# A change to a kernel

A Trainium2 kernel in raw Bass. Each change is traced through the code before it is run; then its result is given, and at the end why.

## The inputs

From the reference program:

~~~python
D_MODEL = 1024
BATCH = 1
SEQ = 256
DEPTH = 1
HEAD_DIM = 64
N_HEADS_MIX = 8
BRANCH_WIDTH = N_HEADS_MIX * HEAD_DIM
N_BRANCHES = 3
IDX_HEADS = 16
IDX_DIM = 64
TOPK_MAX = 256
Q_BLOCK = 128
D_FF = 4 * D_MODEL
LN_EPS = 1e-5
DEEPNORM_ALPHA = (2.0 * DEPTH) ** 0.25
DEEPNORM_BETA = (8.0 * DEPTH) ** -0.25
FORGET_BIAS_MEAN = 3.0
IN_SIZES = (
    BRANCH_WIDTH, BRANCH_WIDTH, BRANCH_WIDTH,
    IDX_HEADS * IDX_DIM, IDX_DIM, IDX_HEADS,
    BRANCH_WIDTH, BRANCH_WIDTH, BRANCH_WIDTH,
    N_HEADS_MIX,
    BRANCH_WIDTH, BRANCH_WIDTH, BRANCH_WIDTH,
    N_BRANCHES * D_MODEL,
)
V_SECTIONS = (2, 8, 12)
IN_COLS = sum(IN_SIZES)
CHUNK = 64
EPS = 1e-6
HG_HEADS = 8
HG_DK = 128
HG_DV = D_MODEL // HG_HEADS
HG_WIDTH_K = HG_HEADS * HG_DK
HG_WIDTH_V = HG_HEADS * HG_DV
GDN_QK_HEADS = 8
GDN_V_HEADS = 16
GDN_DK = 128
GDN_DV = 128
GDN_WIDTH_K = GDN_QK_HEADS * GDN_DK
GDN_WIDTH_V = GDN_V_HEADS * GDN_DV
CONV_K = 4
D_FF_2 = 2816
IN_WIDTH = sum(IN_SIZES_2)
def setup_inputs(seed=0):
    out = dict(first_inputs(seed))
    for name, value in second_inputs(seed + 1).items():
        if name != "x":
            out[name + "_2"] = value
    return out
def setup_inputs(seed=0):
    import zlib
    import numpy as np
    out = dict(_drawn_inputs(seed))
    spreads = {}
    factors = {'b_forget': 59.528,
     'hgrn_lb_logits_2': 3.314,
     'hgrn_out_norm_2': 4.25,
     'gdn_out_norm_2': 3.673,
     'ffn2_norm_2': 3.152}
    for name, (base, spread) in spreads.items():
        noise = np.random.default_rng([zlib.crc32(name.encode()), seed]).standard_normal(out[name].shape)
        drawn = base * np.exp(spread * noise) if base else spread * noise
        out[name] = __import__('jax').numpy.asarray(drawn.astype(out[name].dtype))
    for name, factor in factors.items():
        out[name] = (out[name] * factor).astype(out[name].dtype)
    return out
~~~

## The kernel

This version passes the check below. Parts that the changes do not touch are left out, as marked.

~~~python
from contextlib import ExitStack
import concourse.bass as bass
from concourse import mybir
ALU = mybir.AluOpType
ACT = mybir.ActivationFunctionType
AX_X = mybir.AxisListType.X
F32 = mybir.dt.float32
F32R = mybir.dt.float32r
I32 = mybir.dt.int32
ds = bass.ds
P = 128
T = 256
# ... lines 13 to 25 left out
CHUNK = KT * CW
RING = 3
# ... lines 28 to 37 left out
GH = 8
# ... lines 39 to 65 left out
def emit(nc, ctx, a, out):
    def sb(name, shape, dt=F32):
        return ctx.enter_context(nc.sbuf_tensor(name, shape, dt))
    def sem(name):
        return ctx.enter_context(nc.semaphore(name))
    w_raw = sb("w_raw", [P, RING, CHUNK])
    w_hi = sb("w_hi", [P, RING, CHUNK], F32R)
    w_lo = sb("w_lo", [P, RING, CHUNK], F32R)
    xa = sb("xa", [P, 2, KT, T], F32R)
    xa_hi, xa_lo = xa[:, 0, :, :], xa[:, 1, :, :]
# ... lines 76 to 78 left out
    ident = sb("ident", [P, P])
# ... lines 80 to 83 left out
    lmask, lmask_t = masks[:, 0, :, :], masks[:, 1, :, :]
# ... lines 85 to 87 left out
    arena = sb("arena", [P, ARENA])
# ... lines 89 to 197 left out
    G = ctx.enter_context(nc.psum_tensor("G", [P, 2, 512], F32))
    M = ctx.enter_context(nc.psum_tensor("M", [P, 6, 512], F32))
# ... lines 200 to 231 left out
    hi_ready = sem("hi_ready")
    lo_ready = sem("lo_ready")
# ... lines 234 to 266 left out
    f_ready, lnf_ready, dd_ready, lev_exp, wl_ready, lev_done, sc_used, tok_done, tok_ready = (
        sem(n) for n in ("f_ready", "lnf_ready", "dd_ready", "lev_exp", "wl_ready", "lev_done", "sc_used", "tok_done",
                         "tok_ready"))
# ... lines 270 to 307 left out
    def _(sp):
        def slot_free(c):
            if isinstance(c, int) and c < RING:
                return
            sp.wait_ge(lo_ready, c - RING + 1)
# ... lines 313 to 318 left out
        def load_two(c, slot, w, col0, col1):
            slot_free(c)
            sp.dma_start(cols(w_raw, slot)[:, :, 0:P], w[:, :, ds(col0, P)]).then_inc(w_loaded[slot], 16)
            sp.dma_start(cols(w_raw, slot)[:, :, P:CW], w[:, :, ds(col1, P)]).then_inc(w_loaded[slot], 16)
        def load_tok(c, slot, part, h):
            slot_free(c)
            k = slice(4 * part, 4 * part + 4)
            for at, col in ((0, O_HI), (P, O_HG)):
                sp.dma_start(rows4(w_raw, slot)[:, :, at:at + P], w_in2[:, k, ds(col + h * P, P)]).then_inc(w_loaded[slot], 16)
            sp.dma_start(rows4(w_raw, slot)[:, :, T:2 * T], w_in2[:, k, ds(O_GZ + h * CW, CW)]).then_inc(w_loaded[slot], 16)
        def load_rows(c, slot, w, k):
            slot_free(c)
            for j in range(2):
                sp.dma_start(rows2(w_raw, slot)[:, j:j + 1, :], w[:, ds(k + j, 1), :]).then_inc(w_loaded[slot], 16)
# ... lines 333 to 348 left out
        c0 = FIRST["pairs"]
# ... lines 350 to 354 left out
        c0 = FIRST["branch"]
# ... lines 356 to 379 left out
        c0 = FIRST["ff"]
# ... lines 381 to 409 left out
        c0 = FIRST["heads"]
# ... lines 411 to 440 left out
    def _(pool):
# ... lines 442 to 445 left out
        def settle():
            pool.wait_ge(built, b[0])
# ... lines 448 to 499 left out
    def _(act):
        def settle():
            nc.scalar.drain()
        def split(base, i=0, step=0):
# ... lines 504 to 506 left out
            act.wait_ge(w_loaded[slot], loads(base) + i * (loads(base + step) - loads(base)))
            if base >= RING:
                act.wait_ge(gemm_done, c - RING + 1)
            if isinstance(c, int) and c == 0:
                nc.scalar.activation(small_cols(w_hi), small_cols(w_raw), ACT.Copy).then_inc(hi_ready, 1)
            else:
                nc.scalar.activation(w_hi[:, slot, :], w_raw[:, slot, :], ACT.Copy).then_inc(hi_ready, 1)
        def split_half(c, h):
# ... lines 515 to 517 left out
            part = slice(CHUNK // 2 * h, CHUNK // 2 * (h + 1))
            ins = nc.scalar.activation(w_hi[:, slot, part], w_raw[:, slot, part], ACT.Copy)
            if h == 1:
                ins.then_inc(hi_ready, 1)
        def x_hi(n):
            for i in range(TT):
                for h in range(2):
                    act.wait_ge(xt_done, 4 * n + 2 * i + h + 1)
                    nc.scalar.activation(xa_hi[:, 4 * h:4 * h + 4, P * i:P * i + P], x_half(i, h), ACT.Copy).then_inc(xh_ready, 1)
# ... lines 527 to 545 left out
        def gate_copy(c, bank, tile):
            act.wait_ge(gemm_done, c + 1)
            nc.scalar.activation(gates[:, ds(tile, 2), :].rearrange("p n t -> p (n t)"), G[:, bank, :],
                                 ACT.Copy).then_inc(evac[bank], 1)
# ... lines 550 to 555 left out
        c0 = FIRST["pairs"]
# ... lines 557 to 563 left out
        def pt_copy(n, bank, dst, p):
            act.wait_ge(pt_done[n], p + 1)
            nc.scalar.activation(dst, M[:, bank:bank + 2, 0:3 * P], ACT.Copy).then_inc(pt_ready[n], 1)
        def o_hi(n, bank, p):
            act.wait_ge(o_done[n], p + 1)
            nc.scalar.activation(xb_hi[:, ds(4 * n + p, 1), :].rearrange("p k t -> p (k t)"),
                                 M[:, bank, 0:T], ACT.Copy).then_inc(oh_ready[n], 1)
# ... lines 571 to 594 left out
        c0 = FIRST["branch"]
        with act.Fori(0, 2) as half:
# ... lines 597 to 601 left out
            nc.scalar.activation(xa_hi[:, ds(half * 4, 4), :].rearrange("p k t -> p (k t)"), mrg,
                                 ACT.Copy, scale=0.5).then_inc(mh_ready, 1)
        log_exp_set()
        c0 = FIRST["wout"]
# ... lines 606 to 623 left out
        def ff_relu(c, n):
            act.wait_ge(gemm_done, c + 1)
            nc.scalar.activation(ffr[:, 0, :], G[:, n, :], ACT.Relu).then_inc(ffr_ready, 1)
# ... lines 627 to 631 left out
        c0 = FIRST["ff"]
# ... lines 633 to 665 left out
        def ffn(c0, h0):
            def hidden(c, i, step, n, k, tile, last=False):
                if last:
                    act.wait_ge(gemm_done, c + 1)
                    nc.scalar.activation(ffn_s[:, n, :], G[:, n, 0:T], ACT.Silu).then_inc(ffr_ready, 1)
# ... lines 671 to 675 left out
                split(c + RING, i, step)
# ... lines 677 to 700 left out
        c0 = FIRST["ffn1"]
# ... lines 702 to 720 left out
        c0 = FIRST["heads"]
        def head(i, gemm, main):
# ... lines 723 to 725 left out
            def act_split(base):
                split(base, i, 6)
            def chunk_done(j):
                act.wait_ge(gemm_done, c0 + j + 1 + i * 6)
            def raw_copy(j):
# ... lines 731 to 733 left out
                nc.scalar.activation(raw[:, 2 * j:2 * j + 2, 4:4 + T], G[:, 1 - j, :].rearrange("p (n t) -> p n t", n=2),
# ... lines 735 to 753 left out
            def z_copy(l):
                if not main:
                    return
                act.wait_ge(zz_done, l + (i - 1) * 6)
                if l == LEVELS - 1:
                    nc.scalar.activation(halved(zi.rearrange("p i e c -> p (i e c)"), l, 0), packed(M[:, 3, 0:T], l),
                                         ACT.Copy).then_inc(zc_ready, 1)
                    return
                for e in range(2):
                    rows = slice(HD * e, HD * e + HD)
                    ins = nc.scalar.activation(zd[rows, :, e, :],
                                               M[rows, 3, 0:T].rearrange("p (i e c) -> p i e c", i=TT, e=2)[:, :, e, :], ACT.Copy)
                ins.then_inc(zc_ready, 1)
# ... lines 767 to 776 left out
            def o_hi(n, k0, k1):
                if n == 1:
                    act.wait_ge(gemm_done, FIRST["yh"])
                act.wait_ge(hfin, k1)
                nc.scalar.activation(xa_hi[:, k0:k1, :], o_h[:, k0:k1, :], ACT.Copy).then_inc(ohh_ready, 1)
            def y_copy(l):
                if not main:
                    return
                act.wait_ge(yt_done, l + 1 + (i - 1) * 6)
                if l == 0:
                    nc.scalar.activation(yc.rearrange("p i c -> p (i c)"), M[:, 5, 0:T], ACT.Copy).then_inc(yy_ready, 1)
                elif l < LEVELS - 2:
                    nc.scalar.activation(halved(yc.rearrange("p i c -> p (i c)"), l, 1), halved(M[:, 5, 0:T], l, 1),
                                         ACT.Copy).then_inc(yy_ready, 1)
                else:
                    nc.scalar.activation(yi.rearrange("p i e c -> p (i e c)"), M[:, 5, :], ACT.Copy).then_inc(yy_ready, 1)
            def token_rstd(out_, o, total, rstd, scale):
                n = o.shape[1]
                for x in range(n):
                    nc.scalar.activation(out_[:, x, :], o[:, x, :], ACT.Square, scale=scale, accum_out=total[:, x:x + 1])
                settle()
# ... lines 798 to 808 stand in the diff
                act_split(c0 + 5 + RING - 6)
            if main:
                compact(1)
                z_copy(2)
                y_copy(1)
# ... lines 814 to 819 left out
            z_copy(3)
            y_copy(2)
            first_tap(0)
            split_j(0)
            if not gemm:
                o_hi(2, 4, GH - 1)
                split_half(FIRST["yh"] + 2, 1)
            compact(3)
            z_copy(4)
            y_copy(3)
# ... lines 830 to 834 left out
            z_copy(5)
            y_copy(4)
# ... lines 837 to 842 left out
            z_copy(6)
            y_copy(5)
# ... lines 845 to 850 left out
            if gemm:
# ... lines 852 to 854 left out
                nc.scalar.activation(hq, G[:, 1, 0:T], ACT.Silu)
            log_exp_set()
            if gemm:
                settle()
                nc.scalar.activation(eh, G[:, 1, T:2 * T], ACT.Exp, scale=-1.0).then_inc(evac[1], 1)
# ... lines 860 to 870 left out
            if not gemm:
                act.wait_ge(hss_done, GH)
                nc.scalar.activation(xa_hi[:, GH - 1, :], M[:, 1, T:2 * T], ACT.Copy, scale=vec[:, V_HN:V_HN + 1]
# ... lines 874 to 886 left out
            if gemm:
# ... lines 888 to 892 left out
                nc.scalar.activation(gates2[:, ds(i, 1), :, :].rearrange("p n b t -> p (n b t)"), G[:, 0, :], ACT.Copy
# ... lines 894 to 917 left out
        with act.Fori(1, GH) as i:
            head(i, True, True)
        head(GH, False, True)
        for c in range(FIRST["yh"] + 2, FIRST["wout2"] - 4):
            split(c + RING)
        for u in range(4):
            act.wait_ge(ym_ready, 2 * u + 2)
            nc.scalar.activation(xa_hi[:, 2 * u:2 * u + 2, :], o_h[:, 2 * u:2 * u + 2, :], ACT.Copy).then_inc(ymh_ready, 1)
            split(FIRST["wout2"] - 4 + u + RING)
        c0 = FIRST["wout2"]
# ... lines 928 to 940 left out
    def _(dve):
        v = nc.vector
        def settle():
            v.drain()
        def low_of(dst, src, hi):
            return v.tensor_tensor(dst, src, hi.bitcast(F32), ALU.subtract)
        def w_low(base, i=0, step=0):
            slot, c = base % RING, base + i * step
            if isinstance(c, int) and c >= CHUNKS:
# ... lines 950 to 959 stand in the diff
            for i in range(TT):
                dve.wait_ge(xh_ready, 4 * n + 2 * i + h + 1)
                low_of(xa_lo[:, 4 * h:4 * h + 4, P * i:P * i + P], x_half(i, h),
                       xa_hi[:, 4 * h:4 * h + 4, P * i:P * i + P]).then_inc(xl_ready, 1)
        def x_low(n):
# ... lines 965 to 967 left out
        dve.wait_ge(hi_ready, 1)
        low_of(small_cols(w_lo), small_cols(w_raw), small_cols(w_hi)).then_inc(lo_ready, 1)
        def qi_copy(u):
# ... lines 971 to 974 left out
            v.tensor_copy(qi_t[:, u % 2, :], G[:, c % 2, :]).then_inc(evac[c % 2], 1)
# ... lines 976 to 978 left out
        v.tensor_copy(ki_t, G[:, 0, 0:T])
        v.tensor_copy(wi_t[0:SMALL, :], G[0:SMALL, 0, T:2 * T]).then_inc(evac[0], 1)
# ... lines 981 to 1003 left out
        def va_copy(u):
            c = FIRST["va"] + u
            dve.wait_ge(gemm_done, c + 1)
            v.tensor_copy(va[:, :, CW * u:CW * u + CW], G[:, c % 2, :].rearrange("p (i c) -> p i c", i=TT)
# ... lines 1008 to 1045 left out
        c0 = FIRST["pairs"]
        w_low(13)
        def pair_copy(j, p, q_t, k_t):
            dve.wait_ge(gemm_done, c0 + j + 1 + p * 6)
            bank = (c0 + j) % 2
            v.tensor_scalar(q_t, G[:, bank, 0:T], HD ** -0.5, None, ALU.mult)
            v.tensor_copy(k_t, G[:, bank, T:2 * T]).then_inc(evac[bank], 1)
# ... lines 1053 to 1064 left out
        def o_low(n, bank, p):
            dve.wait_ge(oh_ready[n], p + 1)
            low_of(xb_lo[:, ds(4 * n + p, 1), :].rearrange("p k t -> p (k t)"), M[:, bank, 0:T],
# ... lines 1068 to 1072 left out
        with dve.Fori(0, PAIRS) as p:
# ... lines 1074 to 1099 left out
            v.tensor_copy(vfs, G[:, (c0 + 3) % 2, :].rearrange("p (i c) -> p i c", i=TT)).then_inc(evac[(c0 + 3) % 2], 1)
# ... lines 1101 to 1119 left out
        c0 = FIRST["branch"]
        with dve.Fori(0, 2) as half:
# ... lines 1122 to 1139 left out
            v.scalar_tensor_tensor(out=xa_lo[:, ds(half * 4, 4), :].rearrange("p k t -> p (k t)"), in0=mrg, scalar=0.5,
                                   in1=xa_hi[:, ds(half * 4, 4), :].rearrange("p k t -> p (k t)").bitcast(F32),
# ... lines 1142 to 1185 left out
        c0 = FIRST["wout"]
# ... lines 1187 to 1201 left out
        v.tensor_tensor(lb1, vec[:, V_LB0:V_LB0 + GH], vec[:, V_LB1:V_LB1 + GH], ALU.subtract).then_inc(vec_ready, 1)
# ... lines 1203 to 1221 left out
        c0 = FIRST["ff"]
# ... lines 1223 to 1255 left out
        def ffn(c0, h0):
            def hidden(c, i, step, n, tile, k, last=False):
                if last:
                    dve.sem_inc(ffn_step, 1)
                    dve.wait_ge(ffr_ready, k + 3 - H_FFN1)
                    v.tensor_tensor(ffn_h[:, n, :], ffn_s[:, n, :], G[:, n, T:2 * T], ALU.mult).then_inc(ffn_step, 1)
                    v.drain().then_inc(evac[n], 1)
                else:
                    dve.wait_ge(gemm_done, c + 1 + i * step)
# ... lines 1265 to 1271 left out
                low_of(xb_lo[:, tile, :], ffn_h[:, n, :], xb_hi[:, tile, :]).then_inc(h_ready, 1)
# ... lines 1273 to 1291 left out
        c0 = FIRST["ff"]
        w_low(c0 + 30 + RING)
        w_low(c0 + 31 + RING)
        c0 = FIRST["ffn1"]
        ffn(c0, H_FFN1)
        sum_and_norm(3, c0 + 33, 0.5, 4, gain_mix, lambda: w_low_half(c0 + 31 + RING, 0))
        x_low(3)
        w_low_half(c0 + 31 + RING, 1)
        w_low(c0 + 32 + RING)
        dve.wait_ge(gemm_done, FIRST["ba"] + 1)
        v.tensor_copy(ab_t, G[:, 0, 0:T]).then_inc(evac[0], 1)
# ... lines 1303 to 1331 left out
        c0 = FIRST["heads"]
# ... lines 1333 to 1341 left out
        def delta_gate(i):
            dve.wait_ge(grs_ready, i)
            for b in range(TT):
                for e in range(2):
                    x, at = 2 * b + e, T + P * e
                    ins = v.scalar_tensor_tensor(out=zi[:, b, e, :], in0=M[:, 5, P * x:P * x + P], scalar=o_rstd[:, x:x + 1],
                                                 in1=tok[:, b, at:at + P], op0=ALU.mult, op1=ALU.mult)
            ins.then_inc(gsq_ready, 1)
# ... lines 1350 to 1355 left out
        def head(i, gemm, main):
# ... lines 1357 to 1369 left out
            def w_low_j(j):
                if gemm:
                    w_low(c0 + j + RING, i, 6)
            def middle(l):
                if l > 2 and not main:
                    return
                if l == 8:
                    v.tensor_tensor(dd[:, 0, 0:P], hb[:, 0:P], hb[:, P - 1:P].to_broadcast([P, P]), ALU.subtract
                                    ).then_inc(dd_ready, 1)
                    return
                sz = 1 << (l - 1)
                blocks = hb.rearrange("p (n s) -> p n s", s=2 * sz)
                v.tensor_tensor(dd[:, l % 2, :].rearrange("p (n s) -> p n s", s=2 * sz), blocks,
                                blocks[:, :, sz - 1:sz].to_broadcast([P, P // sz, 2 * sz]), ALU.subtract).then_inc(dd_ready, 1)
# ... lines 1384 to 1396 left out
            def scored(l):
                if not main:
                    return
                dve.wait_ge(lev_done, l + 1 + (i - 1) * 9)
                ps = M[:, 2 - 2 * (l % 2), 0:P] if 0 < l < 8 else M[:, 1 if l == 0 else 0, 0:T]
                both_b = [P, 2, P]
                if l == 0:
                    v.tensor_tensor(sct[:, 0:T].rearrange("p (i c) -> p i c", i=2), ps.rearrange("p (i c) -> p i c", i=2),
                                    ident[:].unsqueeze(1).to_broadcast(both_b), ALU.mult).then_inc(sc_used, 1)
                elif l == 8:
                    v.tensor_copy(sct[:, P:3 * P], ps).then_inc(sc_used, 1)
                else:
                    dve.sem_inc(waited, 1)
                    sz = 1 << (l - 1)
                    v.copy_predicated(crossed(sct[:, sz:], P - sz, l - 1),
                                      crossed(lmask[:, l - 1, sz:].bitcast(I32), LEVELS * P - sz, l - 1),
                                      crossed(ps[:, sz:], -sz, l - 1)).then_inc(sc_used, 1)
                settle()
            def inverse(l):
                if not main:
                    return
                sz = 1 << l
                shape = [P, 4, HD // sz, sz]
                if l < LEVELS - 1:
                    dve.wait_ge(ww_done, l + (i - 1) * 5)
                    dve.sem_inc(waited, 1)
                    v.copy_predicated(halved4(xi, l, 0), halved(lmask_t[:, l, :].bitcast(I32), l, 0).unsqueeze(1).to_broadcast(shape),
                                      packed(M[:, 4, 0:T], l).rearrange("p (x n) s -> p x n s", x=4)).then_inc(xx_ready, 1)
                else:
                    dve.wait_ge(wt_done, i)
                    dve.sem_inc(waited, 1)
                    v.copy_predicated(halved4(yi, l, 1), halved(lmask[:, l, :].bitcast(I32), l, 1).unsqueeze(1).to_broadcast(shape),
                                      packed(M[:, 5, 0:T], l).rearrange("p (x n) s -> p x n s", x=4)).then_inc(yy_ready, 1)
            def o_low(k, k0, k1):
                dve.wait_ge(ohh_ready, k)
                low_of(xa_lo[:, k0:k1, :], o_h[:, k0:k1, :], xa_hi[:, k0:k1, :]).then_inc(ohl_ready, 1)
            def gam_copy():
                v.tensor_copy(gst.rearrange("p i e -> p (i e)"), gams[:, ds(i, 1), :, :].rearrange("p h i e -> p (h i e)")
                              ).then_inc(gbc_ready, 1)
            decayed(1)
# ... lines 1437 to 1446 stand in the diff
            scored(1)
            middle(4)
            decayed(3)
            inverse(2)
            scored(2)
            middle(5)
            decayed(4)
            if not gemm:
                w_low_half(FIRST["yh"] + 1, 0)
# ... lines 1456 to 1460 left out
            middle(6)
            inverse(3)
            scored(3)
            if not gemm:
                o_low(2, 4, GH - 1)
                w_low_half(FIRST["yh"] + 1, 1)
            tap(1, 0)
            w_low_j(0)
            inverse(4)
            decayed(5)
            scored(4)
            middle(7)
            decayed(6)
            tap(2, 0)
            scored(5)
            middle(8)
            inverse(5)
            scored(6)
# ... lines 1479 to 1483 left out
            scored(7)
            inverse(6)
            tap(3, 2)
            scored(8)
# ... lines 1488 to 1495 left out
            w_low_j(1)
# ... lines 1497 to 1501 left out
            if not gemm:
                w_low_half(FIRST["yh"] + 2, 0)
# ... lines 1504 to 1513 left out
            if not gemm:
                hgrn_gate(i)
                w_low_half(FIRST["yh"] + 2, 1)
# ... lines 1517 to 1519 left out
            if main:
                dve.wait_ge(vn1_done, i)
                for e in range(2):
                    ins = v.tensor_scalar(vn1[:, e, :], M[:, 3, T + P * e:T + P * e + P], bst[:, 1, e:e + 1], None, ALU.mult)
                ins.then_inc(vn1_ready, 1)
# ... lines 1525 to 1531 stand in the diff
                v.tensor_scalar(hf, hr, lb1[:, ds(i, 1)], lb[:, ds(i, 1)], ALU.mult, ALU.add)
                v.scalar_tensor_tensor(out=hk, in0=eh, scalar=lb1[:, ds(i, 1)], in1=hr,
                                       op0=ALU.mult, op1=ALU.mult).then_inc(qk_ready, 1)
                settle()
                v.tensor_scalar(hf, hf, 2.0 ** -63, None, ALU.max).then_inc(f_ready, 1)
            w_low_j(2)
# ... lines 1538 to 1554 left out
            if main and gemm:
                delta_gate(i)
            if gemm:
                dve.wait_ge(lt_ready, i + 1)
                diag = lt.rearrange("p e (b c) -> p e b c", b=3)[:, :, 0:3:2, :]
                v.tensor_tensor(diag, diag, tri[:].unsqueeze(1).unsqueeze(1).to_broadcast([P, 2, 2, P]), ALU.mult)
                v.tensor_copy(yi, ident[:].unsqueeze(1).unsqueeze(1).to_broadcast([P, TT, 2, P]))
                dve.wait_ge(lnf_ready, i + 1)
# ... lines 1563 to 1568 stand in the diff
                    for b in range(TT):
                        v.scalar_tensor_tensor(out=nt[:, b, e, :], in0=kk[:, 2 * b, :], scalar=nbst[:, b, e:e + 1],
                                               in1=lt[:, e, 2 * P * b:2 * P * b + P], op0=ALU.mult, op1=ALU.mult)
                settle()
                v.copy_predicated(yi, lmask[:, 0, :].bitcast(I32).unsqueeze(1).unsqueeze(1).to_broadcast([P, TT, 2, P]), nt)
                v.drain().then_inc(y0_ready, 1)
                if main:
                    delta_out_low(i)
                v.tensor_tensor(mt, kk[:, 1, :].unsqueeze(1).to_broadcast([P, 2, P]), lt[:, :, P:T], ALU.mult)
                settle()
                for e in range(2):
# ... lines 1580 to 1591 stand in the diff
            head(i, True, True)
        head(GH, False, True)
        def sum_low(u):
            dve.wait_ge(ymh_ready, u + 1)
            low_of(xa_lo[:, 2 * u:2 * u + 2, :], o_h[:, 2 * u:2 * u + 2, :], xa_hi[:, 2 * u:2 * u + 2, :]).then_inc(yml_ready, 1)
        dve.wait_ge(gate2_tanh, GH)
        for n in range(4):
            dve.wait_ge(gemm_done, FIRST["yh"] + n + 1)
# ... lines 1600 to 1605 stand in the diff
        for n in range(8):
            dve.wait_ge(gemm_done, FIRST["yg"] + n + 1)
            v.tensor_reduce(hrs, G[:, n % 2, :].rearrange("p (h t) -> p t h", h=2), AX_X, ALU.add).then_inc(evac[n % 2], 1)
            settle()
            v.scalar_tensor_tensor(out=hrs, in0=gates2[:, n, 1, :], scalar=1.0, in1=hrs, op0=ALU.add, op1=ALU.mult)
# ... lines 1611 to 1617 left out
        c0 = FIRST["wout2"]
# ... lines 1619 to 1628 left out
    def _(pe):
        mm = nc.tensor.matmul
        def weights_ready(c):
            pe.wait_ge(lo_ready, c + 1)
# ... lines 1633 to 1640 left out
        def wide_gemm(slot, n):
            wh, wl = cols(w_hi, slot), cols(w_lo, slot)
            for j in range(2):
                bank, at = wide_bank(n, j), P * j
                both_parts = bank.rearrange("p (h t) -> p h t", h=2)
                for k in range(KT):
                    mm(both_parts, wh[:, k, at:at + P], xa[:, :, k, :], start=k == 0, stop=False)
                for k in range(KT):
                    ins = mm(bank[:, 0:T], wl[:, k, at:at + P], xa_hi[:, k, :], start=False, stop=k == KT - 1)
            ins.then_inc(gemm_done, 1)
        def first_gemm(slot, bank, n, groups=2):
            wh, wl = cols(w_hi, slot), cols(w_lo, slot)
            for j in range(groups):
                out_, at = bank[:, T * j:T * j + T], slice(P * j, P * j + P)
                for k in range(KT):
                    if j == 0 and k % 4 == 0:
                        pe.wait_ge(xh_ready, 4 * n + 3 + k // 4)
                    mm(out_, wl[:, k, at], xa_hi[:, k, :], start=k == 0, stop=False)
                    mm(out_, wh[:, k, at], xa_hi[:, k, :], start=False, stop=False)
                for k in range(KT):
                    if j == 0 and k % 4 == 0:
                        pe.wait_ge(xl_ready, 4 * n + 2 + k // 2)
                    ins = mm(out_, wh[:, k, at], xa_lo[:, k, :], start=False, stop=k == KT - 1)
            ins.then_inc(gemm_done, 1)
        def col_gemm(slot, bank, widths=(P, P), between=None):
            wh, wl = cols(w_hi, slot), cols(w_lo, slot)
            for j, n in enumerate(widths):
                if j == 1 and between:
                    between()
                for k in range(KT):
                    ins = three(bank[0:n, T * j:T * j + T], (wh[:, k, P * j:P * j + n], wl[:, k, P * j:P * j + n]),
                                (xa_hi[:, k, :], xa_lo[:, k, :]), k == 0, k == KT - 1)
            ins.then_inc(gemm_done, 1)
        def tok_gemm(slot, bank):
            wh, wl = cols(w_hi, slot), cols(w_lo, slot)
            for i in range(TT):
                for k in range(KT):
                    ins = three_x(bank[:, CW * i:CW * i + CW],
                                  (xa_hi[:, k, P * i:P * i + P], xa_lo[:, k, P * i:P * i + P]),
                                  (wh[:, k, :], wl[:, k, :]), k == 0, k == KT - 1)
            ins.then_inc(gemm_done, 1)
        def row_half(slot, x, i, k, h, first, last_):
            wh, wl = rows2(w_hi, slot), rows2(w_lo, slot)
            xh, xl = x
            return three_x(M[:, 2 * i + h, :], (xh[:, k, P * i:P * i + P], xl[:, k, P * i:P * i + P]),
                           (wh[:, k, 512 * h:512 * h + 512], wl[:, k, 512 * h:512 * h + 512]), first, last_)
# ... lines 1687 to 1711 left out
        def transposed(src, i, h):
            for k in range(4):
                at = P * (4 * h + k)
                ins = nc.tensor.transpose(x_half(i, h)[:, k, :], src[:, i, at:at + P], ident[:])
            ins.then_inc(xt_done, 1)
        def spin(count):
            for _ in range(count):
                mm(M[:, 4, 0:512], ident[:], lmask[:, 0:4, :].rearrange("p l c -> p (l c)"), start=True, stop=True)
# ... lines 1720 to 1734 left out
        for _ in range(7):
            mm(M[:, 4, 0:P], ident[:], ident[:], start=True, stop=True)
        pe.wait_ge(xl_ready, 4)
        def high_first(c, bank, widths=(P, P)):
            wh, wl = cols(w_hi, c % RING), cols(w_lo, c % RING)
            pe.wait_ge(hi_ready, c + 1)
            for j, n in enumerate(widths):
                out_, at = bank[0:n, T * j:T * j + T], slice(P * j, P * j + n)
                for k in range(KT):
                    mm(out_, wh[:, k, at], xa_hi[:, k, :], start=k == 0, stop=False)
                    mm(out_, wh[:, k, at], xa_lo[:, k, :], start=False, stop=False)
                if j == 0:
                    weights_ready(c)
                for k in range(KT):
                    ins = mm(out_, wl[:, k, at], xa_hi[:, k, :], start=False, stop=k == KT - 1)
            ins.then_inc(gemm_done, 1)
        high_first(0, G[:, 0, :], (P, SMALL))
# ... lines 1752 to 1754 left out
        def static_chunk(c, gemm):
            weights_ready(c)
            bank_free(c)
            gemm(c % RING, G[:, c % 2, :])
# ... lines 1759 to 1770 left out
        high_first(1, G[:, 1, :])
        pe.wait_ge(evac[0], 1)
        for i in range(TT):
            ins = nc.tensor.transpose(M[:, 4, SMALL * i:SMALL * i + SMALL], wi_t[0:SMALL, P * i:P * i + P],
                                      ident[0:SMALL, 0:SMALL])
# ... lines 1776 to 1792 left out
        c0 = FIRST["pairs"]
        pe.wait_ge(relu_ready, 4)
        pe.wait_ge(c_ready, 1)
        def pair_chunk(j, p, gemm):
            weights_ready(c0 + j + p * 6)
            pe.wait_ge(evac[(c0 + j) % 2], (c0 + j) // 2 + p * 3)
            gemm((c0 + j) % RING, G[:, (c0 + j) % 2, :])
        def copied(j, p):
            pe.wait_ge(evac[(c0 + j) % 2], (c0 + j) // 2 + 1 + p * 3)
        def scores(n, bank, q, k, p):
            for e in range(2):
                lo_ = HD * e
                mm(M[:, bank + e, 0:P], q[lo_:lo_ + HD, 0:P], k[lo_:lo_ + HD, 0:P], start=True, stop=True)
                ins = mm(M[:, bank + e, P:3 * P], q[lo_:lo_ + HD, P:T], k[lo_:lo_ + HD, :], start=True, stop=True)
            ins.then_inc(sc_done[n], 1)
        def prob_t(n, bank, lg, p):
            pe.wait_ge(prob_ready[n], p + 1)
            for e in range(2):
                for b in range(3):
                    ins = nc.tensor.transpose(M[:, bank + e, P * b:P * b + P], lg[:, e, P * b:P * b + P], ident[:])
            ins.then_inc(pt_done[n], 1)
        def values(n, bank, v0, v1, pt):
            for e in range(2):
                o = M[HD * e:HD * e + HD, bank, 0:T]
# ... lines 1817 to 1819 left out
        with pe.Fori(0, PAIRS) as p:
# ... lines 1821 to 1831 left out
            for e in range(2):
                for b in range(TT):
                    ins = nc.tensor.transpose(M[:, 2 + e, P * b:P * b + P], cq[:, b, e:e + 1].to_broadcast([P, P]), ident[:])
# ... lines 1835 to 1857 left out
            pair_chunk(5, p, lambda slot, bank: col_gemm(slot, bank, between=lambda: prob_t(1, 2, log_fo, p)))
            pe.wait_ge(pt_ready[1], p + 1)
            values(1, 2, vfs[:, 0, 0:P], vfs[:, 1, 0:P], pt_f)
        c0 = FIRST["branch"]
        for n in range(6):
            i, slot = n % 3, (c0 + n) % RING
            weights_ready(c0 + n)
# ... lines 1865 to 1868 left out
            wh = w_hi[:, slot, :].rearrange("p (k c) -> p k c", c=512)
            wl = w_lo[:, slot, :].rearrange("p (k c) -> p k c", c=512)
            for j in range(4):
                for k in range(4):
                    ins = three(M[:, 2 * i + j // 2, T * (j % 2):T * (j % 2) + T],
                                (wh[:, k, P * j:P * j + P], wl[:, k, P * j:P * j + P]),
                                (xb_hi[:, 4 * i + k, :], xb_lo[:, 4 * i + k, :]), k == 0, k == 3)
            ins.then_inc(gemm_done, 1)
        c0 = FIRST["wout"]
        pe.wait_ge(branch_used, 5)
        for u in range(2):
            weights_ready(c0 + u)
            pe.wait_ge(ml_ready, 1)
            row_gemm((c0 + u) % RING, x_rows(xa_hi, xa_lo, 2 * u), u == 0)
        weights_ready(c0 + 2)
        pe.wait_ge(ml_ready, 2)
        last_rows((c0 + 2) % RING, x_rows(xa_hi, xa_lo, 4), c0 % RING, x_rows(xa_hi, xa_lo, 6),
                  lambda: weights_ready(c0 + 3))
# ... lines 1887 to 1889 left out
        nc.tensor.transpose(M[:, 4, 0:VECS], vec_rows[0:VECS, :], ident[0:VECS, 0:VECS])
        nc.tensor.transpose(M[:, 4, P:2 * P], conv_rows, ident[:]).then_inc(vec_done, 1)
        c0 = FIRST["ff"]
        for g in range(FF_STEPS):
            n, c = g % 2, c0 + max(2 * g - 1, 0)
            weights_ready(c)
            pe.wait_ge(evac[n], EV_FF[n] + g // 2)
            if g == 0:
                first_gemm(c % RING, G[:, n, :], 1)
            elif g == FF_STEPS - 1:
                col_gemm(c % RING, G[:, n, :])
            else:
                wide_gemm(c % RING, n)
            if 0 < g < FF_STEPS - 1:
                weights_ready(c + 1)
# ... lines 1905 to 1907 left out
        weights_ready(c)
        pe.wait_ge(h_ready, 15)
        def last_ff2():
            weights_ready(c0 + 31)
            pe.wait_ge(h_ready, 16)
        last_rows(c % RING, x_rows(xb_hi, xb_lo, 4), (c + 1) % RING, x_rows(xb_hi, xb_lo, 0), last_ff2)
        def ffn(c0, ev, h0, n_x):
            def up(c, i, step, n, turn, last=False):
                weights_ready(c + i * step)
                pe.wait_ge(evac[n], ev[n] + turn)
                if isinstance(c, int) and c == c0:
                    first_gemm(c % RING, G[:, n, :], n_x)
                elif last:
                    col_gemm(c % RING, G[:, n, :])
                else:
                    wide_gemm(c % RING, n)
            def down(c, i, step, r, g, first):
                weights_ready(c + i * step)
# ... lines 1926 to 1941 left out
            weights_ready(c)
            pe.wait_ge(h_ready, h0 + STEPS - 2)
            def last_down():
                weights_ready(c0 + 32)
# ... lines 1946 to 1951 left out
        weights_ready(c)
        pe.wait_ge(evac[0], EV_BA)
        first_gemm(c % RING, G[:, 0, :], 3, 1)
        def ab_turned():
            pe.wait_ge(ab_copied, 1)
            for i in range(TT):
                at = 2 * VH * i
                ins = nc.tensor.transpose(M[:, 5, at:at + 2 * VH], ab_t[0:2 * VH, P * i:P * i + P],
                                          ident[0:2 * VH, 0:2 * VH])
# ... lines 1961 to 1966 left out
        c0 = FIRST["heads"]
        def delta_turned(i):
            pe.wait_ge(gsq_ready, i)
            for e in range(2):
                for b in range(TT):
                    ins = nc.tensor.transpose(M[:, 4, T * e + P * b:T * e + P * b + P], zi[:, b, e, :], ident[:])
            ins.then_inc(gss_done, 1)
        def yh_part(tile, k0, k1):
            c = FIRST["yh"] + tile // 2
            if k0 == 0:
                weights_ready(c)
                if tile < 2:
                    pe.wait_ge(evac[tile], EV_Y[tile])
                elif tile == 2:
                    pe.wait_ge(sc_used, 7 + (GH - 1) * 9)
# ... lines 1982 to 1985 left out
            wh, wl = cols(w_hi, c % RING), cols(w_lo, c % RING)
            at = P * (tile % 2)
            for k in range(k0, k1):
                ins = three(yh_bank(tile), (wh[:, k, at:at + P], wl[:, k, at:at + P]), (xa_hi[:, k, :], xa_lo[:, k, :]),
                            k == 0, k == KT - 1)
            if k1 == KT and tile % 2 == 1:
                ins.then_inc(gemm_done, 1)
# ... lines 1993 to 2003 stand in the diff
                part, b, k0 = n // 4, n % 4 // 2, 2 * (n % 2)
                if n % 4 == 0:
                    weights_ready(c0 + 4 + part + i * 6)
                if n == 0:
                    pe.wait_ge(evac[1], EV_HEADS[1] + 2 + i * 3)
                wh, wl = rows4(w_hi, (c0 + 4 + part) % RING), rows4(w_lo, (c0 + 4 + part) % RING)
                blk = slice(P * b, P * b + P)
                for k in range(k0, k0 + 2):
                    x = 4 * part + k
                    ins = three_x(G[:, 1, :] if b == 0 else M[:, 0, :], (xa_hi[:, x, blk], xa_lo[:, x, blk]),
                                  (wh[:, k, :], wl[:, k, :]), x == 0, x == KT - 1)
# ... lines 2015 to 2018 left out
            def quarter(n, part=None):
                if not gemm:
                    return early_yh(n) if part != 0 else None
                if n >= 16:
                    return token_quarter(n - 16)
# ... lines 2024 to 2034 stand in the diff
                if n == 3 and part != 0:
                    ins.then_inc(gemm_done, 1)
            def level(l):
                if not main:
                    return
# ... lines 2040 to 2049 left out
                if l == 8:
                    nc.tensor.transpose(M[:, 0, 0:P], sct[:, P:T], ident[:])
# ... lines 2052 to 2094 left out
            def inv_t(l):
                if not main:
                    return
                if l < LEVELS - 2:
                    pe.wait_ge(xc_ready, l + 1 + (i - 1) * 5)
                    for b in range(TT):
                        ins = nc.tensor.transpose(M[:, 5, P * b:P * b + P], xc[:, b, :, :].rearrange("p e c -> p (e c)"), ident[:])
# ... lines 2102 to 2104 left out
                for b in range(TT):
                    for e in range(2):
                        at = T * b + P * e
                        ins = nc.tensor.transpose(M[:, 5, at:at + P], xi[:, b, e, :], ident[:])
# ... lines 2109 to 2140 left out
            def hgrn_turned():
                pe.wait_ge(hsq_ready, i)
                for b in range(TT):
                    blk = slice(P * b, P * b + P)
                    ins = nc.tensor.transpose(M[:, 1, T + P * b:T + P * b + P], hrs[:, blk], ident[:])
# ... lines 2146 to 2176 left out
            if gemm:
                pe.wait_ge(gbc_ready, i + 1)
                for b in range(TT):
                    for e in range(2):
                        ins = nc.tensor.transpose(M[:, 3, T * b + P * e:T * b + P * e + P],
                                                  gst[:, b, e:e + 1].to_broadcast([P, P]), ident[:])
# ... lines 2183 to 2185 left out
            if gemm:
                pe.wait_ge(rs_ready, i + 1)
                for b in range(TT):
                    for e in range(2):
                        ins = nc.tensor.transpose(M[:, 2, T * b + P * e:T * b + P * e + P], acc[:, 2 + e, P * b:P * b + P],
                                                  ident[:])
# ... lines 2192 to 2196 left out
            if gemm:
# ... lines 2198 to 2200 left out
                for bank, x in ((2, acc[:, 1, :]), (3, acc[:, 0, :])):
                    mm(M[:, bank, 0:T], acc[:, 1, 0:P], x, start=True, stop=True)
                    ins = mm(M[:, bank, T:3 * P], acc[:, 1, P:T], x[:, P:T], start=True, stop=True)
# ... lines 2204 to 2206 left out
            if gemm:
                pe.wait_ge(y0_ready, i + 1)
                for b in range(TT):
                    for e in range(2):
                        at = T * b + P * e
                        ins = nc.tensor.transpose(M[:, 5, at:at + P], yi[:, b, e, :], ident[:])
# ... lines 2213 to 2216 left out
        with pe.Fori(1, GH) as i:
            head(i, True, True)
        head(GH, False, True)
        pe.wait_ge(ohl_ready, 3)
        for tile in range(KT):
            yh_part(tile, GH - 1 if tile < 4 else 0, GH)
            if tile == 4:
                delta_turned(GH)
        pe.wait_ge(ogl_ready, GH)
        for n in range(8):
            c = FIRST["yg"] + n
            weights_ready(c)
            pe.wait_ge(evac[n % 2], EV_Y[n % 2] + 2 + n // 2)
            wh = w_hi[:, c % RING, :].rearrange("p (k c) -> p k c", c=P)
            wl_ = w_lo[:, c % RING, :].rearrange("p (k c) -> p k c", c=P)
            for k in range(16):
                mm(G[:, n % 2, :].rearrange("p (h t) -> p h t", h=2), wh[:, k, :], xb[:, :, k, :], start=k == 0, stop=False)
# ... lines 2234 to 2236 left out
        c0 = FIRST["wout2"]
# ... lines 2238 to 2269 left out
~~~

## The check

Each version is built for the chip and then run in the instruction-level simulator with its race detector on. The run must end, and the outputs must be finite and agree with the reference within bounds. A version can fail by a data race, a semaphore race, a deadlock, NaN or inf, wrong values, a read of memory that it has not written, or a refusal by the build. The simulator fills memory that was never written with NaN and refuses most reads of bytes that still belong to an earlier tile.

## Change 1, to the kernel above

~~~diff
--- before.py
+++ after.py
@@ -798,11 +798,12 @@
                 nc.scalar.activation(rstd, total, ACT.Ln, scale=1.0 / P, bias=eps[:, 1:2])
                 settle()
                 return nc.scalar.activation(rstd, rstd, ACT.Exp, scale=-0.5)
+            if main:
+                z_copy(1)
+                y_copy(0)
             if not gemm:
                 o_hi(1, 0, 4)
             if main:
-                z_copy(1)
-                y_copy(0)
                 act.wait_ge(gemm_done, c0 + i * 6)
                 nc.scalar.activation(tok[:, 1, :], M[:, 0, :], ACT.Copy).then_inc(tok_ready, 1)
             if main and gemm:
@@ -950,10 +951,11 @@
                 return
             dve.wait_ge(hi_ready, c + 1)
             low_of(w_lo[:, slot, :], w_raw[:, slot, :], w_hi[:, slot, :]).then_inc(lo_ready, 1)
-        def w_low_half(c, h):
-            dve.wait_ge(hi_ready, c + 1)
+        def w_low_half(base, h, i=0, step=0):
+            slot = base % RING
+            dve.wait_ge(hi_ready, base + i * step + 1)
             part = slice(CHUNK // 2 * h, CHUNK // 2 * (h + 1))
-            ins = low_of(w_lo[:, c % RING, part], w_raw[:, c % RING, part], w_hi[:, c % RING, part])
+            ins = low_of(w_lo[:, slot, part], w_raw[:, slot, part], w_hi[:, slot, part])
             if h == 1:
                 ins.then_inc(lo_ready, 1)
         def x_low_half(n, h):
@@ -1437,10 +1439,10 @@
             decayed(2)
             if main and gemm:
                 w_low(c0 + 4 + RING - 6, i, 6)
+            scored(0)
+            inverse(1)
             if not gemm:
                 o_low(1, 0, 4)
-            scored(0)
-            inverse(1)
             middle(3)
             if main and gemm:
                 w_low(c0 + 5 + RING - 6, i, 6)
@@ -1525,7 +1527,6 @@
                 if not gemm:
                     dve.wait_ge(ohh_ready, 3)
                     gain_low(xa_lo[:, GH - 1, :], M[:, 1, T:2 * T], V_HN, xa_hi[:, GH - 1, :]).then_inc(ohl_ready, 1)
-                    delta_gate(i)
                 else:
                     hgrn_gate(i)
             if gemm:
@@ -1563,6 +1564,9 @@
                 for b in range(TT):
                     v.tensor_tensor_scan(hb[:, P * b:P * b + P], ones[:], hf[:, P * b:P * b + P], 0.0, ALU.mult, ALU.add)
                 settle()
+                w_low_half(c0 + 3 + RING, 0, i, 6)
+                middle(1)
+                middle(2)
                 dve.wait_ge(kq_done, i + 1)
                 kk = M[:, 2, 0:3 * P].rearrange("p (b c) -> p b c", b=3)
                 for e in range(2):
@@ -1580,12 +1584,9 @@
                     ins = v.scalar_tensor_tensor(out=lt[:, e, :], in0=M[:, 3, 0:3 * P], scalar=QSCALE, in1=lt[:, e, :],
                                                  op0=ALU.mult, op1=ALU.mult)
                 ins.then_inc(lt2_ready, 1)
-                middle(1)
-                middle(2)
-            w_low_j(3)
-            if gemm:
                 dve.wait_ge(tok_done, i + 1)
                 v.tensor_copy(tok[:, 0, :], G[:, 1, :]).then_inc(evac[1], 1)
+                w_low_half(c0 + 3 + RING, 1, i, 6)
             settle()
         head(0, True, False)
         with dve.Fori(1, GH) as i:
@@ -1600,6 +1601,8 @@
             for tile in (2 * n, 2 * n + 1):
                 v.scalar_tensor_tensor(out=o_h[:, tile, :], in0=gates2[:, tile, 0, :], scalar=1.0, in1=yh_bank(tile),
                                        op0=ALU.add, op1=ALU.mult).then_inc(evac[tile % 2] if n % 2 == 0 else yh_used, 1)
+            if n == 0:
+                delta_gate(GH)
             if n == 2:
                 delta_out_low(GH)
             w_low(FIRST["yh"] + n + RING)
@@ -1993,11 +1996,14 @@
         def early_yh(n):
             parts = ([(tile, k) for ks in (range(0, 4), range(4, GH - 1)) for tile in range(2) for k in ks]
                      + [(tile, k) for tile in (2, 3) for k in range(GH - 1)])
-            if n in (1, 7):
+            if n in (3, 7):
                 pe.wait_ge(ohl_ready, 1 + n // 7)
+            for _ in range(WARM[n] if n in WARM else 0):
+                mm(M[:, 2, 3 * P:4 * P], ident[:], lmask[:, 0, :], start=True, stop=True)
             for tile, k in parts[EARLY[n][0]:EARLY[n][1]] if n in EARLY else ():
                 yh_part(tile, k, k + 1)
-        EARLY = {1: (0, 2), 2: (2, 3), 3: (3, 5), 4: (5, 6), 5: (6, 8), 7: (8, 10), 8: (10, 11), 9: (11, 13), 10: (13, 14),
+        WARM = {1: 2, 2: 1}
+        EARLY = {3: (0, 2), 4: (2, 4), 5: (4, 6), 6: (6, 7), 7: (7, 9), 8: (9, 11), 9: (11, 13), 10: (13, 14),
                  11: (14, 17), 12: (17, 19), 13: (19, 21), 14: (21, 25), 15: (25, 28)}
         def head(i, gemm, main):
             def token_quarter(n):
@@ -2024,11 +2030,20 @@
                 j, n = n // 4, n % 4
                 slot, bank = (c0 + j) % RING, (j + 1) % 2
                 if n == 0 and part != 1:
-                    weights_ready(c0 + j + i * 6)
+                    pe.wait_ge(hi_ready if j == 0 else lo_ready, c0 + j + i * 6 + 1)
                     pe.wait_ge(evac[bank], EV_HEADS[bank] + j // 2 + i * (2 + bank))
                 wh, wl = cols(w_hi, slot), cols(w_lo, slot)
                 t = n // 2
                 k0, k1 = {None: (0, 4), 0: (0, 2), 1: (2, 4)}[part]
+                if j == 0 and n == 0:
+                    for k in range(k0, k1):
+                        mm(G[:, bank, 0:T], wh[:, k, 0:P], xa_hi[:, k, :], start=k == 0, stop=False)
+                        mm(G[:, bank, 0:T], wh[:, k, 0:P], xa_lo[:, k, :], start=False, stop=False)
+                    if part == 1:
+                        weights_ready(c0 + i * 6)
+                        for k in range(4):
+                            mm(G[:, bank, 0:T], wl[:, k, 0:P], xa_hi[:, k, :], start=False, stop=False)
+                    return
                 for k in range(4 * (n % 2) + k0, 4 * (n % 2) + k1):
                     ins = three(G[:, bank, T * t:T * t + T], (wh[:, k, P * t:P * t + P], wl[:, k, P * t:P * t + P]),
                                 (xa_hi[:, k, :], xa_lo[:, k, :]), k == 0, k == KT - 1)
~~~

### Trace

1. Hunks in order.
   - ACT `head`: `z_copy(1)`, `y_copy(0)` move ahead of `o_hi(1, 0, 4)`.
   - DVE `w_low_half` gains `i`, `step`; it touches `w_lo`, `hi_ready`, `lo_ready`.
   - DVE `o_low(1, 0, 4)` moves after `scored(0)`, `inverse(1)`.
   - `delta_gate(i)` leaves `head(GH)` and becomes `delta_gate(GH)` after yh pair 0; it touches `zi`, `M[:, 5]`, `tok`, `gsq_ready`.
   - `middle(1)`, `middle(2)` and half 0 of chunk `c0+3+RING` move before the `kq_done` wait; half 1 moves after the `tok` copy.
   - PE `early_yh`: the `ohl_ready` wait moves from n=1 to n=3, a new `EARLY` table, and `WARM` matmuls into `M[:, 2, 384:512]`.
   - PE `quarter`: chunk j=0 starts on `hi_ready`, with its low products later.

2. ACT and DVE order in head 8. Can the reordered `o_hi` and `o_low` change a count? `ohh_ready` and `ohl_ready` still receive the k=0..4 part first and the k=4..7 part second. ACT `o_hi(1)` now follows `yt_done` 1+7·6=43, and DVE `o_low(1)` follows `lev_done` 64 and `ww_done` 1+7·5=36. PE waits for `ohl_ready` 1 at n=3 instead of n=1. A cycle would need PE to issue quarter 3 before those transposes and matmuls. The PE call order is left out (2109 to 2176). What prints is that `first_tap(0)`, apparently the use of quarter 3's result, stands on ACT after `y_copy(2)`. That agrees with quarter 3 lying later than inversion step 1, but does not prove it.

3. The `EARLY` table. `parts` is tiles 0,1 × k 0..3 (8 entries), tiles 0,1 × k 4..6 (6, to index 14), then tiles 2,3 × 7 (to 28). The new spans are 0-2, 2-4, 4-6, 6-7, 7-9, 9-11, 11-13, 13-14, 14-17 and on to 28, with no gap or overlap. Up to n=6 the index stays below 7, so only k<4 is read, which `ohl_ready` 1 covers. At n=7, index 7 is tile 1 k=3 and index 8 is tile 0 k=4; the wait there is `1 + 7//7` = 2, which covers k 4..6. `n//7` is 0 at n=3. The span ends agree with their waits.

4. `w_low_half` by numbers. With base c0+6 and step 6, the slot is (c0+6)%3, constant across trips since 6 is a multiple of 3. Trip i=0 waits `hi_ready` c0+7, i=3 waits c0+25, i=7 waits c0+49. These are the values that the removed `w_low_j(3)` used. Half 0 does not increment; half 1 increments `lo_ready` once. Between them no other `w_low` runs, and the preceding `w_low_j(2)` is chunk c0+5, so `lo_ready` stays in chunk order. The calls with `FIRST["yh"]` leave i=0, step=0 and keep their meaning.

5. Could either half overwrite `w_lo` that PE still reads? ACT `split` waits `gemm_done` c−RING+1 before it increments `hi_ready`, so chunk c0+3 is finished. Could SP refill `w_raw` under half 1? `slot_free` waits `lo_ready`, which only half 1 advances. Both close.

6. The earlier `hi_ready` wait on DVE: does ACT reach the split of c0+6 without something that DVE now produces later? DVE has already passed `lnf_ready` i+1, so ACT has done the logarithm. The split itself needs the load and `gemm_done` for c0+3. ACT's remaining order (874 to 886, 888 to 892 and 894 to 917) and PE's placement of quarters 12 to 15 against the later `y0_ready` and `rs_ready` waits are left out. No printed line closes a cycle.

7. PE with `hi_ready` at j=0. The wait is c0+6i+1, so `w_hi` is complete. `evac[bank]` has bank (0+1)%2=1 and 3 increments per head, the last being the `tok` copy. Part 0 does k=0,1 with `start` on k=0; part 1 does k=2,3, waits `lo_ready`, then adds wl·hi for k=0..3. Quarter 1 follows with k=4..7 and stops. The sum equals the three products of `three` as `high_first` forms them. `xa_lo` was previously also covered by the `lo_ready` wait; for head 0 the ba `first_gemm` has waited `xl_ready` on this queue, and later heads do not rewrite `xa` until head 8. That closes the read.

8. Is `part` ever None for n=0? Then wl for k=0..3 would be missing. Calls are left out; the parameter and its 0 and 1 cases exist in the old code, and the new branch for part 1 agrees with a split quarter 0.

9. Could the late half 1 hang PE? `lo_ready` c0+7+6i follows `tok_done` i+1 on DVE. Token quarters use chunks c0+4 and c0+5, whose low parts come before. PE therefore reaches `tok_done` without chunk c0+6. Closed for those lines.

10. `middle(1)`, `middle(2)`: `hb` is scanned and a `settle()` drains before them. They write `dd[:, 1]` and `dd[:, 0]`, which levels 7 and 8 use too. `scored(8)` has waited `lev_done` of level 8, so ACT's exponentials for those levels are past. `dd_ready` order is unchanged. Whether `dd` shares arena bytes with `lt` or `nt` is left out.

11. `delta_gate(GH)`. DVE first waits `gate2_tanh` GH and `gemm_done` yh+1, writes tiles 0 and 1 out and increments `evac`. PE's tile 4 needs that `evac`, given before `delta_gate`, and then `delta_turned(GH)` waits `gsq_ready` 8. No cycle between PE and DVE. Could a later yh tile overwrite `M[:, 5]` first? Tiles 0, 1, 4 and 5 are released by `evac` and apparently sit in G; tiles 2 and 3 were already begun in head 8; 6 and 7 follow `delta_turned` on PE. ACT's place for `gate2_tanh` relative to `gss_done` is left out. The last `delta_out_low(GH)` stays at n=2, after the gate.

12. `WARM`: 2 matmuls at n=1 and 1 at n=2, in head 8 only, 128 fp32 columns at 384..511, inside bank 2. `ident` and `lmask` have been written long before. `start=True` clears the bank's bits, which the Trainium skill's PSUM page says covers the whole bank, not its data. DVE reads bank 2 at `scored(2)`, `scored(4)`, `scored(6)`, and a PE write beside such a read is a bank collision on that page. The latest earlier readers of bank 2, `kk` in `nt` and `mt`, precede `lt2_ready`. Levels 0 and 1 read banks 1 and 0. The question is whether quarters 1 and 2 come before level 2 or between it and `scored(2)`. The order is left out; quarter 7 paired with `o_low(2)` after `scored(3)` suggests an earlier place for n=1 and 2.

13. Weighing. Counts, slots and product terms agree on printed lines. The riskiest new access is the `WARM` write to bank 2; the printed order of `scored(0)`, `scored(1)` on banks 1 and 0 supports it, without a full proof. The `hi_ready` wait on DVE comes next as a possible hang. A pass is the forecast.

Verdict before the run: it passes the check (chance of passing: 64 in 100).

### Result

The version passed the check. It also gave the right result on a Trainium2 chip.

## Why change 1 passed

A near version failed with a data race:

~~~text
RaceCondition: Single-core race (core 0)
READ(arena) without proper synchronization with prior op WRITE(arena) which is DVE instruction #624, but this READ is only synchronized with DVE instructions through #621.
Prior Instruction I-3207 : DVE TensorScalarPtr wait:S[lnf_ready]>=1 out=[dt.float32@arena_set+6912:[[17800, 128], [1, 128]]] in=[dt.float32@ones_set:[[128, 128], [1, 128]], 0, dt.float32@arena_set+6656:[[17800, 128], [1, 128]]] op0=AluOpType.mult reverse0=False op1=AluOpType.add reverse1=False apply_transpose=False is_tensor_scalar_addr=False is_scalar_tensor_tensor=True is_tensor_tensor_scan=True negate_second_output=False 
[cut]
~~~

From that version to this one:

~~~diff
--- before.py
+++ after.py
@@ -1564,4 +1564,5 @@
                 for b in range(TT):
                     v.tensor_tensor_scan(hb[:, P * b:P * b + P], ones[:], hf[:, P * b:P * b + P], 0.0, ALU.mult, ALU.add)
+                settle()
                 w_low_half(c0 + 3 + RING, 0, i, 6)
                 middle(1)
~~~

The riskiest move puts `middle(1)` and `middle(2)` close behind the scans that write `hb`. Both read `hb` through `blocks`, on the queue that has just written it. The rule comes from the code and two skill pages. The Trainium skill's VectorE page says that the flush after each DVE op does not make a same-engine read-after-write safe. Its PSUM page says that an explicit drain waits until the engine is idle. The line that closes the read is `settle()`, which is `v.drain()`, between the scans and `w_low_half(c0 + 3 + RING, 0, i, 6)`.

The near version lacks only that line. Its message names a write of DVE #624, a scan that waits on `lnf_ready` for 1, so the first scan of head 0. It also names an `arena` read synchronized only through #621. The reader is cut off; likely it is `middle(1)`, because the printed operands of `w_low_half` are `w_lo`, `w_raw` and `w_hi`.

In the kernel before the change the same `settle()` stood after the scans, and `middle(1)` came later still.

The VectorE page also measures that one intervening DVE op removed the staleness in its cases, and `w_low_half` would be such an op. The checker still reports the race; no chip run of the near version is shown.

The trace in hindsight. The forecast was right. Step 10 decided it: "`hb` is scanned and a `settle()` drains before them" is the line whose absence fails the near version, although step 13 ranked the `WARM` write as the riskiest.

Step 2 is false in "the k=0..4 part first and the k=4..7 part second": `o_hi(1, 0, 4)` covers k 0 to 3 and `o_hi(2, 4, GH - 1)` covers k 4 to 6.

Steps 2, 6, 8, 10, 11 and 12 leaned on left-out lines; step 12 guessed where quarters 1 and 2 stand. The clean run settles, for the simulator, the doubts over the `hi_ready` wait, the `part` calls, `dd` in the arena, `delta_gate(GH)` and bank 2. The chip run adds a right result there.

To carry over. When DVE work that reads a buffer is moved up close behind the DVE instruction that writes it, check that an explicit drain, or a semaphore wait that covers that write, stands between them. An unrelated DVE instruction in between did not satisfy the checker here.
